# A change to a kernel

A Trainium2 kernel in Tile. Each change is traced through the code before it is run; then its result is given, and at the end why.

## The inputs

From the reference program:

~~~python
D_MODEL = 2048
BATCH = 1
SEQ = 256
DEPTH = 1
GRID_W = 64
CTX_LEN = 256
EPS = 1e-6
MLA_HEADS = 8
MLA_NOPE = 128
MLA_ROPE = 64
MLA_V = 128
MLA_Q_RANK = 512
MLA_KV_RANK = 512
MLA_SCALE = (MLA_NOPE + MLA_ROPE) ** -0.5
ROPE_BASE = 10000.0
NA_HEADS = 4
NA_HEAD_DIM = 128
NA_KH = 8
NA_KW = 16
NA_SCALE = NA_HEAD_DIM ** -0.5
FN_GROUPS = 4
FN_CH = 128
MLA_WIDTH = MLA_HEADS * MLA_V
NA_WIDTH = NA_HEADS * NA_HEAD_DIM
FN_WIDTH = FN_GROUPS * FN_CH
MIX_WIDTH = MLA_WIDTH + NA_WIDTH + FN_WIDTH
IN_SPLITS = (MLA_Q_RANK, MLA_KV_RANK, MLA_ROPE, NA_WIDTH, NA_WIDTH, NA_WIDTH, FN_WIDTH)
IN_COLS = sum(IN_SPLITS)
D_FF = 5632
CONV_W = 3
Q_BLOCK = 128
HEAD_DIM = 64
A_Q_HEADS = 16
A_KV_HEADS = 4
A_GROUP = A_Q_HEADS // A_KV_HEADS
WINDOW = 128
B_HEADS = 16
BLOCK = 128
D_FF_2 = ((8 * D_MODEL // 3 + 255) // 256) * 256
A_Q_W = A_Q_HEADS * HEAD_DIM
A_KV_W = A_KV_HEADS * HEAD_DIM
B_W = B_HEADS * HEAD_DIM
IN_WIDTH = sum(IN_SPLITS_2)
_drawn_inputs = setup_inputs
def setup_inputs(seed=0):
    out = dict(first_inputs(seed))
    for name, value in second_inputs(seed + 1).items():
        if name != "x":
            out[name + "_2"] = value
    return out
def setup_inputs(seed=0):
    import zlib
    import numpy as np
    out = dict(_drawn_inputs(seed))
    spreads = {}
    factors = {'g_attn': 7.577,
     'g_ffn': 3.292,
     'g_q': 8.0,
     'g_kv': 8.0,
     'na_rpb': 8.0,
     'conv_b': 4.058,
     'norm_mix_g_2': 5.144,
     'sink_logits_2': 17.777,
     'norm_ffn_g_2': 4.065,
     'norm_final_g_2': 7.653}
    for name, (base, spread) in spreads.items():
        noise = np.random.default_rng([zlib.crc32(name.encode()), seed]).standard_normal(out[name].shape)
        drawn = base * np.exp(spread * noise) if base else spread * noise
        out[name] = __import__('jax').numpy.asarray(drawn.astype(out[name].dtype))
    for name, factor in factors.items():
        out[name] = (out[name] * factor).astype(out[name].dtype)
    return out
~~~

## The kernel

This version passes the check below. Parts that the changes do not touch are left out, as marked.

~~~python
import numpy as np
import concourse.bass as bass
import concourse.tile as tile
from concourse import mybir
F32 = mybir.dt.float32
F32R = mybir.dt.float32r
AF = mybir.ActivationFunctionType
ALU = mybir.AluOpType
AX = mybir.AxisListType
PSUM = bass.MemoryType.PSUM
P = 128
T = 256
D = 2048
KD = D // P
EPS = 1e-6
NA_SCALE = 128 ** -0.5
MLA_SCALE = 192 ** -0.5
NEG = -1.0e30
HPAIRS = [(0, 4), (1, 5), (2, 6), (3, 7), (8, 12), (9, 13), (10, 14), (11, 15)]
C_ID, C_ONE, C_SEL = 0, 128, 256
C_PERS = 258
C_COS, C_SIN, C_ROT = 258, 514, 770
C_NA = 898
C_DFC, C_DFL, C_DSL = 962, 1218, 1730
# ... lines 25 to 27 left out
C_END = 3138
V_B = 0
V_GATTN, V_GFFN, V_GFIN, V_NMIX, V_NFFN, V_NFIN = 96, 112, 128, 144, 160, 176
V_GQ, V_GKV = 192, 196
V_CB = 200
V_CW = 288
V_END = 552
NMAN = 14
NWIN = 3
NX = 5
class Stream:
# ... lines 39 to 52 left out
        self.raw = {}
# ... lines 54 to 63 left out
        self.held = 0
        self.ready = {}
    @staticmethod
    def ring_of(tag):
        return "win" if tag == "win1" else "raw"
    def pump_dma(self):
        while self.u_dma < len(self.units) and (self.prev[self.u_dma] is None or self.free[self.prev[self.u_dma]]):
            u = self.u_dma
            tag, ap, n, cuts = self.units[u]
            ring = self.ring_of(tag)
            t = self.rawp[ring].tile([P, 1024 if ring == "win" else 2048], F32, tag=ring, name=f"raw{u}", bufs=self.nraw[ring])
            self.nc.sync.dma_start(t[:, :n], ap)
            self.raw[u] = t
            self.u_dma += 1
    def release(self, u):
        self.free[u] = True
        del self.raw[u]
        self.pos += 1
        self.pump_dma()
    def pump(self):
        self.pump_dma()
        while self.pos < len(self.ops):
# ... lines 86 to 89 left out
            if kind == "split":
                if self.s_split >= self.s_take + self.la:
                    break
                hi = self.hip.tile([P, 1024], F32R, tag="hi", name=f"hi{self.s_split}")
                lo = self.lop.tile([P, 1024], F32R, tag="lo", name=f"lo{self.s_split}")
# ... lines 95 to 99 left out
                if last:
                    self.release(u)
                else:
                    self.pos += 1
            elif kind == "auto":
                self.auto(raw)
                self.release(u)
            else:
                break
    def take(self, tag, n=1):
        self.unhold()
        self.held = n - 1
        s = self.s_take
        assert self.subtag[s] == tag, (tag, self.subtag[s])
        self.s_take += 1
        self.pump()
        if n == 1:
            return self.ready.pop(s)
        return [self.ready.pop(s + i) for i in range(n)]
    def unhold(self):
        self.s_take += self.held
        self.held = 0
        self.pump()
    def take_raw(self, tag):
        self.pump()
        kind, u, a, b, last = self.ops[self.pos]
        assert kind == tag, (kind, tag)
        return self.raw[u]
    def done_raw(self):
        self.release(self.ops[self.pos][1])
        self.pump()
def plan(a):
    units = []
    def add(tag, ap, cuts):
        units.append((tag, ap, cuts[-1] if cuts else ap.shape[-1], cuts))
    H2 = (0, 1024, 2048)
    HQ = (0, 768, 1408)
    mods = [a["wmt"][i] for i in range(64)]
    def mod(n, tag="auto"):
        for _ in range(n):
            units.append((tag, mods.pop(0), 2048, None))
    for kt in range(KD):
        add("wma", a["wma"][kt, 0], None)
# ... lines 143 to 146 left out
    add("kr", a["wkr"], H2)
    mod(1)
    for tag, n, m in (("f", 4, 1), ("qn", 4, 1), ("kn", 4, 4), ("vn", 4, 4)):
        for i in range(n):
            add(tag, a["w" + tag][i], H2)
            if m == 4:
                mod(2)
            elif i % 2:
                mod(1)
    for i in range(3):
        add("uq", a["wuq"][i], H2)
        mod(2 if i else 1)
    for i in range(4):
        add("ukv", a["wukv"][i], H2)
        mod(2 if i < 2 else 1)
    mod(NMAN, "man")
    for i in range(16):
        add("out", a["wout"][i], H2)
        if i % 2 and i < 12:
            mod(1)
    def f1(p):
        add("up", a["wup"][2 * p], H2)
        add("up", a["wup"][2 * p + 1], H2)
    def d1(q):
        for ct in range(16):
            add("down", a["wdown"][q, ct], HQ)
    for i in range(22):
        f1(i)
        if mods and i > 5:
            mod(1)
    assert not mods
    for q in range(4):
# ... lines 179 to 189 left out
    def f2(p):
        add("fin", a["wfin"][2 * p], H2)
        add("fin", a["wfin"][2 * p + 1], H2)
    def d2(q):
        for ct in range(16):
            add("fdn", a["wfdn"][q, ct], HQ)
# ... lines 196 to 202 left out
def emit(tc, nc, a, dump=lambda name, t: None):
    V, S, PE = nc.vector, nc.scalar, nc.tensor
    open_pools = []
    def pool(name, bufs=1, side="left", space=None):
        kw = dict(name=name, bufs=bufs, reuse_waits="tile")
        if space is not None:
            kw["space"] = space
        else:
            kw["side"] = side
        cm = tc.tile_pool(**kw)
        p = cm.__enter__()
        open_pools.append(cm)
        p_cm[id(p)] = cm
        return p
    p_cm = {}
    def close(p):
        cm = p_cm.pop(id(p))
        open_pools.remove(cm)
        cm.__exit__(None, None, None)
    def mm(out, l, r, start, stop, **kw):
        PE.matmul(out, l, r, start=start, stop=stop, **kw)
    def mm3(out, wh, wl, xh, xl, first, last, **kw):
        PE.matmul(out, wh, xh, start=first, stop=False, **kw)
        PE.matmul(out, wh, xl, start=False, stop=False, **kw)
        PE.matmul(out, wl, xh, start=False, stop=last, **kw)
    cpool = pool("const")
    wraw = pool("wraw", 4)
# ... lines 230 to 232 left out
    def bg(n=1):
        while n > 0 and bgq:
            try:
                next(bgq[0])
                n -= 1
            except StopIteration:
                bgq.pop(0)
    def bg_all():
        while bgq:
            bg(1)
    def pipe(tasks, lag=(0, 2, 3)):
        n = len(tasks)
        for tick in range(n + lag[-1]):
            for j in reversed(range(len(lag))):
                t = tick - lag[j]
                if 0 <= t < n:
                    tasks[t][j]()
            yield
    cst = cpool.tile([P, C_PERS], F32, name="cst")
    nc.gpsimd.dma_start(cst, a["cst"][:, 0:C_PERS])
# ... lines 253 to 255 left out
    vec = cpool.tile([P, V_END], F32, name="vec")
    nc.gpsimd.dma_start(vec, a["vec"])
    sinks = cpool.tile([P, 16], F32, name="sinks")
    nc.gpsimd.dma_start(sinks, a["sinks"].partition_broadcast(P))
    modc = cpool.tile([P, 64], F32, name="modc")
    small = pool("small", 4)
    keep = pool("keep")
    K8 = keep.tile([P, 8, T], F32R, name="K8")
    def rsqrt_tok(acc, ntt, psp, pstag, name):
        pm = psp.tile([P, 512], F32, tag=pstag, name=f"pm_{name}")
        for t in range(ntt):
            mm(pm[:, t:t + 1], acc[:, t * P:(t + 1) * P], ones[:, 0:1], True, True)
        return pm
    def rsqrt_of(src, n, inv_dim, y):
        m = small.tile([P, 4], F32, tag="rs_m", name="rs_m")
        s = small.tile([P, 4], F32, tag="rs_s", name="rs_s")
        t = small.tile([P, 4], F32, tag="rs_t", name="rs_t")
        m, s, t = m[:, :n], s[:, :n], t[:, :n]
        V.tensor_scalar(m, src, inv_dim, EPS, op0=ALU.mult, op1=ALU.add)
        S.activation(s, m, AF.Sqrt)
        V.reciprocal(y, s)
        V.tensor_tensor(t, y, y, ALU.mult)
        V.tensor_tensor(t, t, m, ALU.mult)
        V.tensor_scalar(t, t, -0.5, 1.5, op0=ALU.mult, op1=ALU.add)
        V.tensor_tensor(y, y, t, ALU.mult)
    def diag_tok(y, ntt):
        dgs = []
        for t in range(ntt):
            dg = small.tile([P, P], F32, tag="rs_d", name="rs_d", bufs=2)
            V.tensor_scalar(dg, ident, y[:, t:t + 1], None, op0=ALU.mult)
            dgs.append(dg)
        return dgs
    def bcast_diag(dgs, pb):
        for t, dg in enumerate(dgs):
            mm(pb[:, t * P:(t + 1) * P], ones, dg, True, True)
    def bcast_tok(y, ntt, psp, pstag, name):
        pb = psp.tile([P, 512], F32, tag=pstag, name=f"pb_{name}")
        for t in range(0, ntt, 2):
            bcast_diag(diag_tok(y[:, t:t + 2], 2), pb[:, t * P:])
        return pb[:, :ntt * P]
    def norm_rows(acc, rb, psp, pstag, wp):
        ps = psp.tile([P, 512], F32, tag=pstag, name="ps_nr")[:, 0:T]
        mm(ps, ones, acc, True, True)
        m = wp.tile([P, T], F32, tag="nr_m", name="nr_m", bufs=1)
        t = wp.tile([P, T], F32, tag="nr_t", name="nr_t", bufs=1)
        V.tensor_scalar(m, ps, 1.0 / D, EPS, op0=ALU.mult, op1=ALU.add)
        S.activation(rb, m, AF.Abs_reciprocal_sqrt)
        V.tensor_tensor(t, rb, m, ALU.mult)
        V.scalar_tensor_tensor(t, t, -0.5, rb, op0=ALU.mult, op1=ALU.mult)
        V.scalar_tensor_tensor(rb, t, 1.5, rb, op0=ALU.add, op1=ALU.mult)
    nmod = [0]
    def mod_mac(raw):
        i = nmod[0]
        nmod[0] += 1
        V.tensor_tensor_reduce(raw, raw, sb, 1.0, 0.0, ALU.mult, ALU.add, modc[:, i:i + 1])
    def mod_step():
        mod_mac(ws.take_raw("man"))
        ws.done_raw()
    sbp = pool("sbp", side="right")
    sb = sbp.tile([P, D], F32, name="sb")
    hp = pool("hp")
    Hh = hp.tile([P, KD, 512], F32R, name="Hh")
    Hl = hp.tile([P, KD, 512], F32R, name="Hl")
    xp = pool("xp", side="right")
    xc = xp.tile([P, KD, 512], F32, name="xc")
    s1 = pool("s1", 2, side="right")
    ws = Stream(nc, plan(a), {"raw": wraw, "win": s1}, whi, wlo, {"raw": 4, "win": NWIN}, 3, lambda raw: mod_mac(raw))
    cvt = s1.tile([P, KD, 2], F32, name="cvt", bufs=1)
    nc.sync.dma_start(cvt, a["cvt"])
    s32 = s1.tile([P, KD, 32], F32, name="s32", bufs=1)
# ... lines 326 to 333 left out
    pcq = [psA.tile([P, 2, 256], F32, tag=f"cq{i}", name=f"pcq{i}") for i in range(2)]
    pckv = [psA.tile([P, 512], F32, tag=f"ck{i}", name=f"pck{i}") for i in range(4)]
    def g1a_q(k):
        hi, lo = wk[0] = ws.take("win1")
        for j in range(4):
            o = pcq[j // 2][:, j % 2]
            for n, (l, r) in enumerate(((hi, Hh), (hi, Hl), (lo, Hh))):
                mm(o, l[:, j * P:(j + 1) * P], r[:, k, 0:T], k == 0 and j % 2 == 0 and n == 0,
                   k == KD - 1 and n == 2, skip_group_check=True)
    def g1a_kv(k, js=range(4)):
        hi, lo = wk[0]
        for j in js:
            mm3(pckv[j], hi[:, 512 + j * P:640 + j * P], lo[:, 512 + j * P:640 + j * P], Hh[:, k], Hl[:, k],
                k == 0, k == KD - 1)
    wk = [None]
    def gemv(kt, half, gps):
        raw = ws.take_raw("wma")
        for kk8 in range(8):
            kk = half * 8 + kk8
            c = kk % 4
            mm(gps[32 * c:32 * c + 32, :], s32[:, kk, :], raw[:, kk8 * 256:(kk8 + 1) * 256],
               kk < 4, kk >= 12, tile_position=(0, 32 * c))
        ws.done_raw()
    def gemv_out(gps):
        gsb = s1.tile([P, 256], F32, tag="gsb", name="gsb")
        V.tensor_copy(gsb, gps)
        return gsb
    def gemv_bank():
        return psG.tile([P, 256], F32, tag="g", name="gps")
    accx = s1.tile([P, 512], F32, name="accx", bufs=1)
    for k in range(KD):
        if k == 0:
            S.activation(accx, xc[:, 0], AF.Square)
        else:
            sq = s1.tile([P, 512], F32, tag="h", name="sq")
# ... lines 369 to 374 left out
    yx = small.tile([P, 4], F32, name="yx", bufs=1)
    pm = rsqrt_tok(accx, 4, psS, "s", "x")
    rsqrt_of(pm[:, 0:4], 4, 1.0 / D, yx)
    rxb = s1.tile([P, 512], F32, name="rxb", bufs=1)
    S.copy(rxb, bcast_tok(yx, 4, psS, "s", "x"))
    b1 = s1.tile([P, 16], F32, name="b1", bufs=1)
    V.tensor_scalar(b1, vec[:, V_B + 16:V_B + 32], 1.0, None, op0=ALU.add)
    for kt in range(KD):
# ... lines 383 to 393 left out
        sps = psS.tile([P, 512], F32, tag="s", name="sps")
        mm(sps[:, 0:2], gsb[:, 0:128], sel, True, True)
        mm(sps[:, 2:4], gsb[:, 128:256], sel, True, True)
        ab = s1.tile([P, 4], F32, tag="ab", name="ab")
# ... lines 398 to 400 left out
        t = s1.tile([P, 512], F32, tag="h", name="xr")
# ... lines 402 to 418 left out
    kr = s2a.tile([P, 512], F32, name="kr")
    qn = s2a.tile([P, 4, T], F32, name="qn")
    kn = s2a.tile([P, 4, 512], F32, name="kn")
    vn = s2a.tile([P, 4, 512], F32, name="vn")
    rqb = s2a.tile([P, T], F32, name="rqb")
    rkb = s2a.tile([P, 512], F32, name="rkb")
    rkt = s2a.tile([P, 8], F32, name="rkt")
    s2b = pool("s2b", side="right")
    cqh, cql = K8[:, 0:4], K8[:, 4:8]
    ckh = s2b.tile([P, 4, 512], F32R, name="ckh")
    ckl = s2b.tile([P, 4, 512], F32R, name="ckl")
    s2f = pool("s2f", side="right")
    fT = s2f.tile([P, 4, T], F32, name="fT")
    rope = s2f.tile([P, 640], F32, name="rope")
# ... lines 433 to 435 left out
    accq = s2w.tile([P, T], F32, name="accq")
    acck = s2w.tile([P, 512], F32, name="acck")
    lat = [x for k in range(4) for x in ((pcq[k // 2][:, k % 2], cqh[:, k], cql[:, k], accq, V_GQ + k, T, k),
                                         (pckv[k], ckh[:, k], ckl[:, k], acck, V_GKV + k, 512, k))]
    for src, h, l, acc, v0, n, k in lat:
        g = vec[:, v0:v0 + 1]
        S.activation(h, src, AF.Identity, scale=g)
        V.scalar_tensor_tensor(l, src, g, h.bitcast(F32), op0=ALU.mult, op1=ALU.subtract)
    for src, h, l, acc, v0, n, k in lat:
        if k == 0:
            S.activation(acc, src, AF.Square)
        else:
            sq = s2w.tile([P, 512], F32, tag="sq", name="sq2", bufs=2)
# ... lines 449 to 456 left out
    def latent_norms():
        pm = pss.tile([P, 512], F32, tag="s", name="pmq")
# ... lines 459 to 463 left out
        rsqrt_of(pm[:, 4:6], 2, 1.0 / 512, rkt[:, 4:6])
        yield
        d = diag_tok(rkt[:, 0:2], 2)
        yield
        pb = pss.tile([P, 512], F32, tag="s", name="pb_q")
        bcast_diag(d, pb)
        S.mul(rqb, pb[:, 0:T], MLA_SCALE)
        d = diag_tok(rkt[:, 2:4], 2)
        yield
        pb = pss.tile([P, 512], F32, tag="s", name="pb_k")
        bcast_diag(d, pb)
        d = diag_tok(rkt[:, 4:6], 2)
        yield
        bcast_diag(d, pb[:, T:])
        S.copy(rkb, pb)
        yield
    bgq.append(latent_norms())
    def unit_T(ps, tag, xh, xl, nk=16, cuts=(8, 16), n1=T, hook=0):
        k = 0
        for c in cuts:
            hi, lo = ws.take(tag)
            base = k
            while k < c:
                j = k - base
                h, l = (xh[k], xl[k]) if isinstance(xh, list) else (xh[:, k, 0:n1], xl[:, k, 0:n1])
                mm3(ps, hi[:, j * P:(j + 1) * P], lo[:, j * P:(j + 1) * P], h, l, k == 0, k == nk - 1)
                k += 1
            bg(hook)
    def gbank(name):
        return psg.tile([P, 512], F32, tag="g", name=name)
    ps = gbank("ps_kr")
    unit_T(ps, "kr", Hh, Hl, n1=512)
    S.copy(kr, ps)
    bg()
    for i in range(4):
# ... lines 499 to 502 left out
        if i % 2:
            S.copy(fT[:, i - 1:i + 1], ps.rearrange("p (a t) -> p a t", a=2))
    for i in range(4):
        if i % 2 == 0:
# ... lines 507 to 511 left out
    for i in range(4):
        ps = gbank("ps_kn")
        unit_T(ps, "kn", Hh, Hl, n1=512)
        S.copy(kn[:, i], ps)
    pv = [pss.tile([P, 512], F32, tag="s", name=f"pv{t}") for t in range(3)]
    pv.append(pso.tile([P, 512], F32, tag="o", name="pv3"))
    for i in range(4):
        for c in range(2):
            hi, lo = ws.take("vn")
            for kk in range(2):
                k = 4 * i + 2 * c + kk
                for t in range(4):
                    for n, (l, r) in enumerate(((Hh, hi), (Hh, lo), (Hl, hi))):
                        mm(pv[t], l[:, k, t * P:(t + 1) * P], r[:, kk * 512:(kk + 1) * 512], k == 0 and n == 0,
                           k == 15 and n == 2)
    for t in range(4):
        if t % 2:
            S.copy(vn[:, t], pv[t])
        else:
            V.tensor_copy(vn[:, t], pv[t])
    bg_all()
# ... lines 533 to 541 left out
    qno = s3o.tile([P, 8, T], F32, name="qno")
    qro = s3o.tile([P, 4, T], F32, name="qro")
    kno = s3o.tile([P, 8, 512], F32, name="kno")
    kro = s3o.tile([P, 512], F32, name="kro")
    vm = s3o.tile([P, 4, 1024], F32, name="vm")
    bm = s3o.tile([P, 2, 4, 256], F32, name="bm")
    nc.gpsimd.dma_start(bm, a["nab"])
    mna = s3o.tile([P, 64], F32, name="mna")
# ... lines 550 to 554 left out
    def split_out(ps_ap, h, l, eng_hi=None):
        S.copy(h, ps_ap)
        V.tensor_tensor(l, ps_ap, h.bitcast(F32), ALU.subtract)
    fp = pool("fp", 2)
    dft = fp.tile([P, 1280], F32, name="dft", bufs=1)
    nc.gpsimd.dma_start(dft, a["cst"][:, C_DFC:C_DFC + 1280])
    wfn = fp.tile([P, 4, P], F32, name="wfn", bufs=1)
# ... lines 562 to 565 left out
    def rotate(src, dst, psp, tag):
        pr = psp.tile([P, 512], F32, tag=tag, name="pr")
        mm(pr[:, 0:T], rotm, src, True, True)
        t1 = fp.tile([P, T], F32, tag="rt", name="rt")
        V.tensor_tensor(t1, pr[:, 0:T], sinb, ALU.mult)
        V.tensor_tensor(dst, src, cosb, ALU.mult)
        V.tensor_tensor(dst, dst, t1, ALU.add)
    def fourier(g):
        st = {}
        def a0():
            pa = pss.tile([P, 2, 256], F32, tag="s", name="pfa")
            for t in range(2):
                mm(pa[:, t], fT[:, g, t * P:(t + 1) * P], dfc, True, True)
            sA = fp.tile([P, 2, 256], F32, tag="fa", name="fa")
            S.copy(sA, pa)
            st["a"] = sA
        def a1():
            sA = st["a"]
            pb = pss.tile([P, 512], F32, tag="s", name="pfb")
            for t in range(2):
                mm(pb[:, 0:T], sA[:, t, 0:128], dfl[:, t], t == 0, False)
                mm(pb[:, 0:T], sA[:, t, 128:256], dsl[:, t], False, t == 1)
            sB = fp.tile([P, T], F32, tag="fb", name="fb")
            V.tensor_copy(sB, pb[:, 0:T])
            st["b"] = sB
        def a2():
            pc = pso.tile([P, 512], F32, tag="o", name="pfc")
            mm(pc[:, 0:T], wfn[:, g], st["b"], True, True)
            split_out(pc[:, 0:T], K8[:, g], K8[:, 4 + g])
        return [a0, a1, a2]
    def krope():
        rotate(kr[:, 0:T], kro[:, 0:T], pso, "o")
        S.copy(kro[:, T:512], kr[:, T:512])
        yield
    bgq.append(krope())
    def bc2(x, n=2):
        return x.unsqueeze(1).to_broadcast([P, n, x.shape[-1]])
    def gate2(ps):
        return ps.rearrange("p (a t) -> p a t", a=2)
# ... lines 605 to 620 left out
    def qrope():
        for j in range(4):
            src = fp.tile([P, T], F32, tag="rsrc", name="rsrc")
            S.copy(src, qro[:, j])
            rotate(src, qro[:, j], pso, "o")
            yield
    bgq.append(qrope())
    bgq.append(pipe([fourier(g) for g in range(4)], (0, 1, 2)))
# ... lines 629 to 643 left out
    onh = opn.tile([P, 4, T], F32R, name="onh")
    onl = opn.tile([P, 4, T], F32R, name="onl")
# ... lines 646 to 648 left out
    def softmax_task(score, bias, mac, vsrc, h, oh, ol, qb, st):
        def f0():
            ps = pss.tile([P, 512], F32, tag="s", name="ps_s")
# ... lines 652 to 654 left out
            nm = small.tile([P, 1], F32, tag="nm", name="nm")
            V.reduce_max(nm, ps, axis=AX.X, negate=True)
            pr = s4.tile([P, 512], F32, tag="p", name="p")
            sm = small.tile([P, 1], F32, tag="sm", name="sm")
# ... lines 659 to 661 left out
            rs = small.tile([P, 1], F32, tag="rsm", name="rsm")
# ... lines 663 to 665 left out
        def f1():
            pt = psg.tile([P, 4, P], F32, tag="g", name="ps_t")
            for k in range(4):
                PE.transpose(pt[:, k], st["p", qb][:, k * P:(k + 1) * P], ident)
            if qb == 0:
                st["pt"] = s4.tile([P, 4, T], F32, tag="pt", name="pt", bufs=2)
            S.copy(st["pt"][:, :, qb * P:(qb + 1) * P], pt)
        def f2():
            if qb == 0:
                return
            o = pso.tile([P, 512], F32, tag="o", name="ps_o")
            for k in range(4):
                mm(o[:, 0:T], vsrc[:, k, h * P:(h + 1) * P], st["pt"][:, k], k == 0, k == 3)
            split_out(o[:, 0:T], oh, ol)
# ... lines 680 to 684 left out
            def score(ps, h=h, qb=qb):
                mm(ps, qn[:, h, qb * P:(qb + 1) * P], kn[:, h], True, True)
# ... lines 687 to 690 left out
            def score(ps, h=h, qb=qb):
                o = 64 * (h % 2)
                mm(ps, qno[:, h, qb * P:(qb + 1) * P], kno[:, h], True, False)
                mm(ps, qro[o:o + 64, h // 2, qb * P:(qb + 1) * P], kro[o:o + 64], False, True)
# ... lines 695 to 716 left out
    X = xres.tile([P, KD, T], F32, name="X")
    for q in range(4):
        nc.gpsimd.dma_start(X[:, 4 * q:4 * q + 4], a["xc"][q][:, :, 0:T])
    acc1 = xres.tile([P, T], F32, name="acc1")
    acc2 = xres.tile([P, T], F32, name="acc2")
    rb = xres.tile([P, T], F32, name="rb")
    rtok = xres.tile([P, 8], F32, name="rtok")
    gt1 = xres.tile([P, 16], F32, name="gt1")
    A2 = xres.tile([P, 16], F32, name="A2")
    B2 = xres.tile([P, 16], F32, name="B2")
    gt2 = xres.tile([P, 16], F32, name="gt2")
# ... lines 728 to 730 left out
    HXh = hx.tile([P, KD, T + 2], F32R, name="HXh")
    HXl = hx.tile([P, KD, T + 2], F32R, name="HXl")
# ... lines 733 to 736 left out
    def accum_sq(acc, src, first, wp, scale=None):
        if first:
            S.activation(acc, src, AF.Square, **({} if scale is None else {"scale": scale}))
        else:
            sq = wp.tile([P, T], F32, tag="sq", name="sq5")
            S.activation(sq, src, AF.Square, **({} if scale is None else {"scale": scale}))
            V.tensor_tensor(acc, acc, sq, ALU.add)
    first = [psg.tile([P, 512], F32, tag="g", name="ps_out") for _ in range(2)]
    for half in range(2):
        for ct in range(4):
            hi, lo = ws.take("out")
            o = first[ct // 2][:, (ct % 2) * T:(ct % 2 + 1) * T]
            for j in range(8):
                k = 8 * half + j
                for n, (w, x) in enumerate(((hi, 0), (hi, 1), (lo, 0))):
                    mm(o, w[:, j * P:(j + 1) * P], o16[x][k], half == 0 and ct % 2 == 0 and j == 0 and n == 0,
                       half == 1 and j == 7 and n == 2, skip_group_check=True)
    for ct in range(16):
        if ct < 4:
            ps = first[ct // 2]
        else:
            if ct % 2 == 0:
                ps = psg.tile([P, 512], F32, tag="g", name="ps_out")
            unit_T(ps[:, (ct % 2) * T:(ct % 2 + 1) * T], "out", o16[0], o16[1])
        for c in (ct - 1, ct) if ct % 2 else ():
            V.scalar_tensor_tensor(X[:, c], ps[:, (c % 2) * T:(c % 2 + 1) * T], gt1[:, c:c + 1], X[:, c],
                                   op0=ALU.mult, op1=ALU.add)
            g = A2[:, c:c + 1]
            S.activation(HXh[:, c, 0:T], X[:, c], AF.Identity, scale=g)
            V.scalar_tensor_tensor(HXl[:, c, 0:T], X[:, c], g, HXh[:, c, 0:T].bitcast(F32), op0=ALU.mult, op1=ALU.subtract)
            accum_sq(acc1, X[:, c], c == 0, w5)
        if ct == 11:
            V.tensor_tensor(B2, modc[:, 32:48], vec[:, V_B + 48:V_B + 64], ALU.add)
            b2 = B2.unsqueeze(2).to_broadcast([P, KD, 2])
            S.copy(HXh[:, :, T:T + 2], b2)
            V.tensor_tensor(HXl[:, :, T:T + 2], b2, HXh[:, :, T:T + 2].bitcast(F32), ALU.subtract)
    dump("X1", X)
    close(w5)
# ... lines 775 to 777 left out
    def norm_tok(acc, y):
        pm = rsqrt_tok(acc, 2, pss, "s", "n")
        rsqrt_of(pm[:, 0:2], 2, 1.0 / D, y)
    hp2 = pool("hp2", side="right")
    Hh = hp2.tile([P, KD, T], F32R, name="Hh2")
    Hl = hp2.tile([P, KD, T], F32R, name="Hl2")
    ap0 = pool("actp0", side="right")
    w6 = pool("w6", 2, side="right")
    def make_h():
        norm_rows(acc1, rb, pss, "s", w6)
        yield
        ht = {}
        for k in range(KD + 1):
            if k < KD:
                ht[k] = w6.tile([P, T], F32, tag="ht", name="ht")
                V.scalar_tensor_tensor(ht[k], X[:, k], A2[:, k:k + 1], rb, op0=ALU.mult, op1=ALU.mult)
                S.activation(Hh[:, k], ht[k], AF.Identity, bias=B2[:, k:k + 1])
            if k:
                j = k - 1
                V.scalar_tensor_tensor(Hl[:, j], ht[j], B2[:, j:j + 1], Hh[:, j].bitcast(F32), op0=ALU.add, op1=ALU.subtract)
            yield
    acts = {}
    aps = [ap0]
    def act_tiles(q):
        if q not in acts:
            pl = aps[q % 2]
            ah = pl.tile([P, 11, T], F32R, tag="ah", name=f"ah{q}")
            al = pl.tile([P, 11, T], F32R, tag="al", name=f"al{q}")
            acts[q] = (ah, al)
        return acts[q]
    def ffn1_pair(p):
        q, j = divmod(p, 11)
        ah, al = act_tiles(q)
        u = w6.tile([P, 2, T], F32, tag="u", name="u")
        if p < NX:
            v = w6.tile([P, 2, T], F32, tag="v", name="v", bufs=1)
            cc = small.tile([P, 2], F32, tag="cc", name="cc", bufs=2)
            pp = (pss, pso, psg)[p % 3]
            ps = [pp.tile([P, 512], F32, tag="sog"[p % 3], name="ps_up0") for i in range(2)]
            for i in range(2):
                unit_T(ps[i][:, 0:T + 2], "up", HXh, HXl, n1=T + 2, hook=1)
            for i in range(2):
                V.tensor_tensor(v[:, i], ps[i][:, 0:T], rb, ALU.mult)
                S.copy(cc[:, i:i + 1], ps[i][:, T:T + 1])
                S.activation(v[:, i], v[:, i], AF.Identity, bias=cc[:, i:i + 1])
            ps = v
        else:
            ps = psg.tile([P, 2, T], F32, tag="g", name="ps_up")
            for i in range(2):
                unit_T(ps[:, i], "up", Hh, Hl)
        for i in range(2):
            col = 44 * i + p
            cw = [vec[:, V_CW + 88 * r + col:V_CW + 88 * r + col + 1] for r in range(3)]
            S.activation(u[:, i], ps[:, i], AF.Identity, bias=vec[:, V_CB + col:V_CB + col + 1], scale=cw[1])
            V.scalar_tensor_tensor(u[:, i, 1:T], ps[:, i, 0:T - 1], cw[0], u[:, i, 1:T], op0=ALU.mult, op1=ALU.add)
            V.scalar_tensor_tensor(u[:, i, 0:T - 1], ps[:, i, 1:T], cw[2], u[:, i, 0:T - 1], op0=ALU.mult, op1=ALU.add)
        sg = w6.tile([P, T], F32, tag="sg", name="sg")
        S.activation(sg, u[:, 0], AF.Silu)
        t = w6.tile([P, T], F32, tag="ht", name="at")
        V.tensor_tensor(t, sg, u[:, 1], ALU.mult)
        S.copy(ah[:, j], t)
        V.tensor_tensor(al[:, j], t, ah[:, j].bitcast(F32), ALU.subtract)
    def down1(q, last_fn):
        ah, al = act_tiles(q)
        for ct in range(16):
            if ct % 2 == 0:
                ps = psg.tile([P, 2, T], F32, tag="g", name="ps_dn")
            unit_T(ps[:, ct % 2], "down", ah, al, nk=11, cuts=(6, 11))
            for c in (ct - 1, ct) if ct % 2 else ():
                V.scalar_tensor_tensor(X[:, c], ps[:, c % 2], gt2[:, c:c + 1], X[:, c], op0=ALU.mult, op1=ALU.add)
                if last_fn:
                    last_fn(c)
    gg = xres.tile([P, 16], F32, name="gg")
    V.tensor_tensor(gg, vec[:, V_GFIN:V_GFIN + 16], vec[:, V_NMIX:V_NMIX + 16], ALU.mult)
    def finish1(ct):
        accum_sq(acc1, X[:, ct], ct == 0, w6)
        accum_sq(acc2, X[:, ct], ct == 0, w6, scale=vec[:, V_GFIN + ct:V_GFIN + ct + 1])
        g = gg[:, ct:ct + 1]
        S.activation(Hh[:, ct], X[:, ct], AF.Identity, scale=g)
        V.scalar_tensor_tensor(Hl[:, ct], X[:, ct], g, Hh[:, ct].bitcast(F32), op0=ALU.mult, op1=ALU.subtract)
    bgq.append(make_h())
    for p in range(22):
        ffn1_pair(p)
        if p == NX - 1:
            bg_all()
            close(hx)
            aps.append(pool("actp1"))
    V.tensor_tensor(gt2, modc[:, 48:64], vec[:, V_B + 80:V_B + 96], ALU.add)
    for q in range(4):
        down1(q, finish1 if q == 3 else None)
        for p in range(11 * (q + 2), min(11 * (q + 3), 44)):
            ffn1_pair(p)
    dump("X2", X)
    close(w6)
# ... lines 872 to 874 left out
    def norms2():
# ... lines 876 to 882 left out
        d = diag_tok(rtok[:, 2:4], 2)
        yield
        pb = pso.tile([P, 512], F32, tag="o", name="pb_n2")
        bcast_diag(d, pb)
        S.copy(rb, pb[:, 0:T])
        d = diag_tok(rtok[:, 0:2], 2)
        yield
        pb = pso.tile([P, 512], F32, tag="o", name="pb_n1")
        bcast_diag(d, pb)
        S.copy(r1b, pb[:, 0:T])
        yield
    bgq.append(norms2())
    bq = pool("bq", side="right")
    qb_ = bq.tile([P, 8, T], F32, name="qb")
    kb_ = bq.tile([P, 8, T], F32, name="kb")
    vb_ = bq.tile([P, 2, 1024], F32, name="vb")
    oap = pool("oap", side="right")
    oah = K8
    oal = oap.tile([P, 8, T], F32R, name="oal")
# ... lines 902 to 909 left out
    gap = c8.tile([P, 16, T], F32, name="ga")
    w8 = pool("w8", 2)
    aq = pool("aq")
    qa_ = aq.tile([P, 8, T], F32, name="qa")
    ka_ = sb[:, 1024:1536].rearrange("p (c t) -> p c t", t=T)
    va_ = sb[:, 1536:2048].rearrange("p (c t) -> p c t", t=T)
    def resid2():
        for ct in range(16):
            V.scalar_tensor_tensor(X[:, ct], X[:, ct], vec[:, V_GFIN + ct:V_GFIN + ct + 1], r1b, op0=ALU.mult, op1=ALU.mult)
            if ct % 4 == 3:
                yield
    def proj_T(tag, n, dst, scale=None):
        for i in range(n):
            if i % 2 == 0:
                ps = psg.tile([P, 512], F32, tag="g", name="ps_" + tag)
            unit_T(ps[:, (i % 2) * T:(i % 2 + 1) * T], tag, Hh, Hl)
            bg(1)
            if i % 2:
                if scale is None:
                    V.tensor_tensor(dst[:, i - 1:i + 1], gate2(ps), bc2(rb), ALU.mult)
                else:
                    V.scalar_tensor_tensor(dst[:, i - 1:i + 1], gate2(ps), scale, bc2(rb), op0=ALU.mult, op1=ALU.mult)
    def proj_N(tag, ncol, nu, dst, c0):
        nk = 16 // nu
        if ncol == 512:
            pn = [psg.tile([P, 512], F32, tag="g", name="ps_" + tag) for t in range(2)]
        else:
            one = psg.tile([P, 512], F32, tag="g", name="ps_" + tag)
# ... lines 938 to 951 left out
    def win_task(j, half, st):
# ... lines 953 to 957 left out
        def f0():
            ps = pss.tile([P, 512], F32, tag="s", name="ps_w")
# ... lines 960 to 962 left out
            s = w8.tile([P, 384], F32, tag="e0", name="sw")
            V.scalar_tensor_tensor(s, d3, slope, ps[:, 0:384], op0=ALU.mult, op1=ALU.add)
            m = small.tile([P, 2], F32, tag="wm", name="wm")
# ... lines 966 to 968 left out
            sm = small.tile([P, 2], F32, tag="wsm", name="wsm")
            S.activation(s[:, 0:128], s[:, 0:128], AF.Exp, bias=m[:, 0:1], accum_out=sm[:, 0:1])
            S.activation(s[:, 128:384], s[:, 128:384], AF.Exp, bias=m[:, 1:2], accum_out=sm[:, 1:2])
            es = small.tile([P, 2], F32, tag="wes", name="wes")
# ... lines 973 to 978 left out
        def f1():
            pt = pss.tile([P, 512], F32, tag="s", name="ps_wt")
            for b in range(3):
                PE.transpose(pt[:, b * P:(b + 1) * P], st["s", half][:, b * P:(b + 1) * P], ident)
            t = w8.tile([P, 384], F32, tag="e1", name="pw")
            S.copy(t, pt[:, 0:384])
            st["t", half] = t
        def f2():
            if half == 0:
                st["o"] = pso.tile([P, 512], F32, tag="o", name="ps_wo")
            t = st["t", half]
            po = st["o"][o:o + 64]
            v = [va_[:, b, kv * 64:kv * 64 + 64] for b in range(2)]
            mm(po[:, 0:128], v[0], t[:, 0:128], True, True, tile_position=(0, o))
            mm(po[:, 128:256], v[0], t[:, 128:256], True, False, tile_position=(0, o))
            mm(po[:, 128:256], v[1], t[:, 256:384], False, True, tile_position=(0, o))
            if half:
                split_out(st["o"][:, 0:T], oah[:, j], oal[:, j])
        return [f0, f1, f2]
    def diag(x):
        return x.rearrange("p (b t) -> p b t", t=128)[:, 0:3:2]
    def stick_task(j, half, st):
        h = 2 * j + half
        o = 64 * half
        def f0():
            z = pss.tile([P, 512], F32, tag="s", name="ps_z")
            st["z", half] = z
            mm(z[:, 0:256], kb_[o:o + 64, j, 0:128], qb_[o:o + 64, j], True, True)
            mm(z[:, 256:384], kb_[o:o + 64, j, 128:256], qb_[o:o + 64, j, 128:256], False, True, skip_group_check=True)
            e = w8.tile([P, 384], F32, tag="e0", name="ez")
            S.activation(e, z[:, 0:384], AF.Abs)
            S.activation(e, e, AF.Exp, scale=-1.0)
            S.activation(e, e, AF.Ln, bias=1.0)
            V.scalar_tensor_tensor(e, z[:, 0:384], 0.0, e, op0=ALU.max, op1=ALU.add)
            V.tensor_tensor(diag(e), diag(e), bc2(m01), ALU.mult)
            st["e", half] = e
        def f1():
            z, e = st["z", half], st["e", half]
            mm(z[:, 0:256], tri, e[:, 0:256], False, True, skip_group_check=True)
            mm(z[:, 256:384], tri, e[:, 256:384], False, True, skip_group_check=True)
            mm(z[:, 128:256], neg1, e[:, 256:384], False, True, skip_group_check=True)
            zd = diag(z[:, 0:384])
            V.tensor_tensor(zd, zd, bc2(mneg), ALU.add)
            t = w8.tile([P, 384], F32, tag="e1", name="at8")
            S.activation(t, z[:, 0:384], AF.Exp)
            st["t", half] = t
        def f2():
            if half == 0:
                st["o"] = pso.tile([P, 512], F32, tag="o", name="ps_so")
            t = st["t", half]
            po = st["o"][o:o + 64]
            mm(po[:, 0:256], vb_[:, 0, h * 64:h * 64 + 64], t[:, 0:256], True, False, tile_position=(0, o))
            mm(po[:, 128:256], vb_[:, 1, h * 64:h * 64 + 64], t[:, 256:384], False, True, tile_position=(0, o))
            if half:
                split_out(st["o"][:, 0:T], obh[:, j], obl[:, j])
        return [f0, f1, f2]
    def pair_tasks(fn):
        ts = []
        for j in range(8):
            st = {}
            ts += [fn(j, 0, st), fn(j, 1, st)]
        return ts
# ... lines 1041 to 1053 left out
    obh = obp.tile([P, 8, T], F32R, name="obh")
    obl = obp.tile([P, 8, T], F32R, name="obl")
    bgq.append(pipe(pair_tasks(stick_task)))
    bgq.append(resid2())
    proj_N("vb", 512, 4, vb_, 512)
    for i in range(16):
        if i % 2 == 0:
            ps = psg.tile([P, 512], F32, tag="g", name="ps_ga")
        unit_T(ps[:, (i % 2) * T:(i % 2 + 1) * T], "ga", Hh, Hl)
        if i % 2:
            V.tensor_tensor(gap[:, i - 1:i + 1], gate2(ps), bc2(rb), ALU.mult)
        bg(1)
    bg_all()
# ... lines 1067 to 1070 left out
    for i in range(16):
        pg = psg.tile([P, 512], F32, tag="g", name="ps_gb")
        unit_T(pg[:, 0:T], "gb", Hh, Hl)
        sgb = w8.tile([P, T], F32, tag="e0", name="sgb")
        V.tensor_tensor(sgb, pg[:, 0:T], rb, ALU.mult)
        S.activation(sgb, sgb, AF.Sigmoid)
        py = psg.tile([P, 2, T], F32, tag="g", name="ps_y")
# ... lines 1078 to 1081 left out
        t = w8.tile([P, T], F32, tag="e1", name="mg")
# ... lines 1083 to 1089 left out
    for k in range(KD):
        S.copy(Hh[:, k], gap[:, k])
        V.tensor_tensor(Hl[:, k], gap[:, k], Hh[:, k].bitcast(F32), ALU.subtract)
    close(w8)
    close(c8)
    hp3 = pool("hp3")
    H3h = hp3.tile([P, KD, T], F32R, name="H3h")
    H3l = hp3.tile([P, KD, T], F32R, name="H3l")
    w9 = pool("w9", 2)
    for ct in range(16):
        if ct % 2 == 0:
            ps = psg.tile([P, 2, T], F32, tag="g", name="ps_out2")
        unit_T(ps[:, ct % 2], "out2", Hh, Hl)
        if ct % 2:
            V.tensor_tensor(X[:, ct - 1:ct + 1], ps, X[:, ct - 1:ct + 1], ALU.add)
        for c in (ct - 1, ct) if ct % 2 else ():
            accum_sq(acc1, X[:, c], c == 0, w9)
            g = vec[:, V_NFFN + c:V_NFFN + c + 1]
            S.activation(H3h[:, c], X[:, c], AF.Identity, scale=g)
            V.scalar_tensor_tensor(H3l[:, c], X[:, c], g, H3h[:, c].bitcast(F32), op0=ALU.mult, op1=ALU.subtract)
    dump("X3", X)
    close(w9)
    close(hp2)
    aps = [pool(f"actp2{i}", side="right") for i in range(2)]
    w6 = pool("w62", 2, side="right")
    acts = {}
    def ffn2_pair(p):
        q, j = divmod(p, 11)
        ah, al = act_tiles(q)
        ps = psg.tile([P, 2, T], F32, tag="g", name="ps_fin")
        for i in range(2):
            unit_T(ps[:, i], "fin", H3h, H3l)
        if p == 0:
            norm_rows(acc1, rb, pso, "o", w6)
        u = w6.tile([P, 2, T], F32, tag="u", name="u2")
        V.tensor_tensor(u, ps, bc2(rb), ALU.mult)
        sg = w6.tile([P, T], F32, tag="sg", name="sg2")
        S.activation(sg, u[:, 0], AF.Silu)
        t = w6.tile([P, T], F32, tag="ht", name="at2")
        V.tensor_tensor(t, sg, u[:, 1], ALU.mult)
        S.copy(ah[:, j], t)
        V.tensor_tensor(al[:, j], t, ah[:, j].bitcast(F32), ALU.subtract)
    def down2(q):
        ah, al = act_tiles(q)
        for ct in range(16):
            if ct % 2 == 0:
                ps = psg.tile([P, 2, T], F32, tag="g", name="ps_dn2")
            unit_T(ps[:, ct % 2], "fdn", ah, al, nk=11, cuts=(6, 11))
            if ct % 2:
                V.tensor_tensor(X[:, ct - 1:ct + 1], ps, X[:, ct - 1:ct + 1], ALU.add)
                if q == 3:
                    accum_sq(acc1, X[:, ct - 1], ct == 1, w6)
                    accum_sq(acc1, X[:, ct], False, w6)
    for p in range(22):
        ffn2_pair(p)
    for q in range(4):
        down2(q)
        for p in range(11 * (q + 2), min(11 * (q + 3), 44)):
            ffn2_pair(p)
    dump("X4", X)
    norm_rows(acc1, rb, pso, "o", w6)
    for ct in range(16):
        V.scalar_tensor_tensor(X[:, ct], X[:, ct], vec[:, V_NFIN + ct:V_NFIN + ct + 1], rb, op0=ALU.mult, op1=ALU.mult)
        if ct % 4 == 3:
            nc.sync.dma_start(a["out"][:, ct - 3:ct + 1], X[:, ct - 3:ct + 1])
    for p in (w6, aps[1], aps[0], hp3):
        close(p)
    while open_pools:
        open_pools.pop().__exit__(None, None, None)
def constants():
# ... lines 1160 to 1183 left out
    c[:, C_NA:C_NA + 64] = np.tile(np.where(ok, 0.0, NEG), (2, 1))
# ... lines 1185 to 1201 left out
def layout(x, c, ctx, c_ctx, w_mod, b_mod, g_attn, g_ffn, w_in, g_q, w_uq, g_kv, w_ukv, na_rpb, w_fnet,
           w_out, w_up, conv_w, conv_b, w_down, g_final, norm_mix_g_2, w_in_2, sink_logits_2,
           w_branch_a_2, w_branch_b_2, w_out_2, norm_ffn_g_2, w_ffn_in_2, w_ffn_down_2, norm_final_g_2):
    A = np.ascontiguousarray
    def cols(w):
        k, n = w.shape
        return A(w.reshape(k // P, P, n // P, P).transpose(2, 1, 0, 3)).reshape(n // P, P, k)
    def wide(w, nc_, nk):
        k, n = w.shape
        v = w.reshape(k // (nk * P), nk, P, n // nc_, nc_).transpose(3, 0, 2, 1, 4)
        return A(v).reshape(-1, P, nk * nc_)
    def feat(v):
        return v.reshape(-1, P).T
# ... lines 1215 to 1250 left out
    def quarters(w):
        return A(w.reshape(4, 11, P, 16, P).transpose(0, 3, 2, 1, 4)).reshape(4, 16, P, 1408)
# ... lines 1253 to 1277 left out
def kernel(**inputs):
# ... lines 1279 to 1282 left out
    aps = {n: nc.dram_tensor(n + "_in", v.shape, mybir.dt.from_np(v.dtype), kind="ExternalInput").ap()
           for n, v in arrays.items()}
    aps["out"] = nc.dram_tensor("out_0", (P, KD, T), F32, kind="ExternalOutput").ap()
# ... lines 1286 to 1292 left out
~~~

## The check

Each version is built for the chip and then run in the instruction-level simulator with its race detector on. The run must end, and the outputs must be finite and agree with the reference within bounds. A version can fail by a data race, a semaphore race, a deadlock, NaN or inf, wrong values, a read of memory that it has not written, or a refusal by the build. The simulator fills memory that was never written with NaN and refuses most reads of bytes that still belong to an earlier tile. Tile gives a tile its slot at its first write; tiles of one tag take their slots in the order in which the code first writes them, while other ready work may be reordered; a deadlock over slots is found when the kernel is built.

## Change 1, to the kernel above

~~~diff
--- before.py
+++ after.py
@@ -155,14 +155,13 @@
                 mod(1)
     for i in range(3):
         add("uq", a["wuq"][i], H2)
-        mod(2 if i else 1)
     for i in range(4):
         add("ukv", a["wukv"][i], H2)
-        mod(2 if i < 2 else 1)
+        mod(1 if i else 0)
     mod(NMAN, "man")
     for i in range(16):
         add("out", a["wout"][i], H2)
-        if i % 2 and i < 12:
+        if i < 12 and i % 6 != 5:
             mod(1)
     def f1(p):
         add("up", a["wup"][2 * p], H2)
@@ -240,6 +239,16 @@
     def bg_all():
         while bgq:
             bg(1)
+    evq = []
+    def step():
+        for g in list(evq):
+            try:
+                next(g)
+            except StopIteration:
+                evq.remove(g)
+    def step_all():
+        while evq:
+            step()
     def pipe(tasks, lag=(0, 2, 3)):
         n = len(tasks)
         for tick in range(n + lag[-1]):
@@ -488,6 +497,7 @@
                 h, l = (xh[k], xl[k]) if isinstance(xh, list) else (xh[:, k, 0:n1], xl[:, k, 0:n1])
                 mm3(ps, hi[:, j * P:(j + 1) * P], lo[:, j * P:(j + 1) * P], h, l, k == 0, k == nk - 1)
                 k += 1
+            step()
             bg(hook)
     def gbank(name):
         return psg.tile([P, 512], F32, tag="g", name=name)
@@ -805,38 +815,46 @@
             al = pl.tile([P, 11, T], F32R, tag="al", name=f"al{q}")
             acts[q] = (ah, al)
         return acts[q]
-    def ffn1_pair(p):
+    def ffn1_evac(p, ps, pre):
         q, j = divmod(p, 11)
         ah, al = act_tiles(q)
         u = w6.tile([P, 2, T], F32, tag="u", name="u")
-        if p < NX:
+        if pre:
             v = w6.tile([P, 2, T], F32, tag="v", name="v", bufs=1)
             cc = small.tile([P, 2], F32, tag="cc", name="cc", bufs=2)
+            for i in range(2):
+                V.tensor_tensor(v[:, i], ps[i][:, 0:T], rb, ALU.mult)
+                S.copy(cc[:, i:i + 1], ps[i][:, T:T + 1])
+            yield
+            for i in range(2):
+                S.activation(v[:, i], v[:, i], AF.Identity, bias=cc[:, i:i + 1])
+            ps = v
+        cw = [[vec[:, c:c + 1] for c in range(V_CW + 44 * i + p, V_END, 88)] for i in range(2)]
+        for i in range(2):
+            S.activation(u[:, i], ps[:, i], AF.Identity, bias=vec[:, V_CB + 44 * i + p:V_CB + 44 * i + p + 1], scale=cw[i][1])
+        for i in range(2):
+            V.scalar_tensor_tensor(u[:, i, 1:T], ps[:, i, 0:T - 1], cw[i][0], u[:, i, 1:T], op0=ALU.mult, op1=ALU.add)
+            V.scalar_tensor_tensor(u[:, i, 0:T - 1], ps[:, i, 1:T], cw[i][2], u[:, i, 0:T - 1], op0=ALU.mult, op1=ALU.add)
+        yield
+        sg = w6.tile([P, T], F32, tag="sg", name="sg")
+        S.activation(sg, u[:, 0], AF.Silu)
+        t = w6.tile([P, T], F32, tag="ht", name="at")
+        V.tensor_tensor(t, sg, u[:, 1], ALU.mult)
+        yield
+        S.copy(ah[:, j], t)
+        V.tensor_tensor(al[:, j], t, ah[:, j].bitcast(F32), ALU.subtract)
+    def ffn1_pair(p):
+        if p < NX:
             pp = (pss, pso, psg)[p % 3]
             ps = [pp.tile([P, 512], F32, tag="sog"[p % 3], name="ps_up0") for i in range(2)]
             for i in range(2):
                 unit_T(ps[i][:, 0:T + 2], "up", HXh, HXl, n1=T + 2, hook=1)
-            for i in range(2):
-                V.tensor_tensor(v[:, i], ps[i][:, 0:T], rb, ALU.mult)
-                S.copy(cc[:, i:i + 1], ps[i][:, T:T + 1])
-                S.activation(v[:, i], v[:, i], AF.Identity, bias=cc[:, i:i + 1])
-            ps = v
         else:
             ps = psg.tile([P, 2, T], F32, tag="g", name="ps_up")
             for i in range(2):
                 unit_T(ps[:, i], "up", Hh, Hl)
-        for i in range(2):
-            col = 44 * i + p
-            cw = [vec[:, V_CW + 88 * r + col:V_CW + 88 * r + col + 1] for r in range(3)]
-            S.activation(u[:, i], ps[:, i], AF.Identity, bias=vec[:, V_CB + col:V_CB + col + 1], scale=cw[1])
-            V.scalar_tensor_tensor(u[:, i, 1:T], ps[:, i, 0:T - 1], cw[0], u[:, i, 1:T], op0=ALU.mult, op1=ALU.add)
-            V.scalar_tensor_tensor(u[:, i, 0:T - 1], ps[:, i, 1:T], cw[2], u[:, i, 0:T - 1], op0=ALU.mult, op1=ALU.add)
-        sg = w6.tile([P, T], F32, tag="sg", name="sg")
-        S.activation(sg, u[:, 0], AF.Silu)
-        t = w6.tile([P, T], F32, tag="ht", name="at")
-        V.tensor_tensor(t, sg, u[:, 1], ALU.mult)
-        S.copy(ah[:, j], t)
-        V.tensor_tensor(al[:, j], t, ah[:, j].bitcast(F32), ALU.subtract)
+        evq.append(ffn1_evac(p, ps, p < NX))
+        step()
     def down1(q, last_fn):
         ah, al = act_tiles(q)
         for ct in range(16):
@@ -860,6 +878,7 @@
         ffn1_pair(p)
         if p == NX - 1:
             bg_all()
+            step_all()
             close(hx)
             aps.append(pool("actp1"))
     V.tensor_tensor(gt2, modc[:, 48:64], vec[:, V_B + 80:V_B + 96], ALU.add)
@@ -868,6 +887,7 @@
         for p in range(11 * (q + 2), min(11 * (q + 3), 44)):
             ffn1_pair(p)
     dump("X2", X)
+    step_all()
     close(w6)
     for p in reversed(aps):
         close(p)
@@ -1113,22 +1133,27 @@
     aps = [pool(f"actp2{i}", side="right") for i in range(2)]
     w6 = pool("w62", 2, side="right")
     acts = {}
-    def ffn2_pair(p):
+    def ffn2_evac(p, ps):
         q, j = divmod(p, 11)
         ah, al = act_tiles(q)
+        u = w6.tile([P, 2, T], F32, tag="u", name="u2")
+        V.tensor_tensor(u, ps, bc2(rb), ALU.mult)
+        sg = w6.tile([P, T], F32, tag="sg", name="sg2")
+        S.activation(sg, u[:, 0], AF.Silu)
+        yield
+        t = w6.tile([P, T], F32, tag="ht", name="at2")
+        V.tensor_tensor(t, sg, u[:, 1], ALU.mult)
+        S.copy(ah[:, j], t)
+        yield
+        V.tensor_tensor(al[:, j], t, ah[:, j].bitcast(F32), ALU.subtract)
+    def ffn2_pair(p):
         ps = psg.tile([P, 2, T], F32, tag="g", name="ps_fin")
         for i in range(2):
             unit_T(ps[:, i], "fin", H3h, H3l)
         if p == 0:
             norm_rows(acc1, rb, pso, "o", w6)
-        u = w6.tile([P, 2, T], F32, tag="u", name="u2")
-        V.tensor_tensor(u, ps, bc2(rb), ALU.mult)
-        sg = w6.tile([P, T], F32, tag="sg", name="sg2")
-        S.activation(sg, u[:, 0], AF.Silu)
-        t = w6.tile([P, T], F32, tag="ht", name="at2")
-        V.tensor_tensor(t, sg, u[:, 1], ALU.mult)
-        S.copy(ah[:, j], t)
-        V.tensor_tensor(al[:, j], t, ah[:, j].bitcast(F32), ALU.subtract)
+        evq.append(ffn2_evac(p, ps))
+        step()
     def down2(q):
         ah, al = act_tiles(q)
         for ct in range(16):
~~~

### Trace

1. Hunks in order.
- `plan`: the `uq`/`ukv` mod counts and the `out` rule change; this moves `wmt` units inside the `raw` ring and moves the times when `modc` columns are written.
- `evq`, `step`, `step_all`: a new list of generators.
- `unit_T`: `step()` after each cut, before `bg(hook)`.
- `ffn1_pair` is split into matmuls plus generator `ffn1_evac`, touching tags `u`, `v`, `cc`, `sg`, `ht`, `ah`, `al`; `cw` is built by a `range`.
- `step_all()` before `close(hx)` and before `close(w6)`.
- `ffn2_pair` is split the same way into `ffn2_evac`.

2. Mod count. Let x be the mods added by left-out lines 143-146. Both versions give `kr` 1, `f` 2, `qn` 2, `kn` 8 and `vn` 8, which is 21. Before: `uq` 1+2+2=5, `ukv` 2+2+1+1=6, `man` 14, `out` 6, so 52+x. After: `uq` 0, `ukv` 0+1+1+1=3, `man` 14, `out` for i in 0-4 and 6-10, 10, so 48+x. The loop `if mods and i > 5` offers i=6..21, sixteen places. The remainder is 16-x, at most 16, so `assert not mods` holds for every x ≥ 0.

3. Are the `modc` columns there in time? `nmod` counts in order. `B2` reads `modc[:, 32:48]` at `ct == 11`, needing 48 macs. Before the `out` units 38+x are planned, and the mods after out 0-4 and 6-10 bring 48+x, all planned ahead of unit out 11. The stream consumes `ops` in order, so taking out 11 forces them; at x=0 this fits exactly. `gt2` reads `48:64` after pair 21. At x=0 the last mod follows `f1(21)`'s second unit. On the last `take` of that unit `s_take` is raised before `pump`, and `s_split` then equals `s_take` at least, below `s_take + la` with la 3 unless already ahead. So the pump runs past the last split to the `auto` op. Its raw tile depends only on a ring predecessor already released. `gt2` is emitted after.

4. `gt1` and `A2` are filled in left-out lines 728-736; those are not visible. By then 38+x mods are planned ahead of the first `out` unit, which covers columns 0-31 if those are the ones used.

5. Could the extra mods between out 0 and out 3 jam the four-slot `raw` ring? The first takes run `half` outside `ct`, which would matter if four raws were held at once. In the passing order out0, out1, mod, out2, out3, unit out3 already reuses out0's slot, so holding all four until second halves would already have blocked. Ops therefore run unit by unit, and extra mods only spread the ring.

6. Generator timing. A pair has two `unit_T` calls with two cuts each, so four `step()` calls, plus one after `append`. The preliminary evac has four segments: one at its own pair, the others at cuts 1, 2 and 3 of the next. The later form has three. Thus evac p is exhausted before evac p+1 begins; `evq` never holds two live ones.

7. Are PSUM banks held longer? In the `pre` form both reads of each `ps[i]` (`tensor_tensor` and `S.copy(cc...)`) are in segment one. In the other form the `u` activations and both `scalar_tensor_tensor` lines per i are also before the first yield. The ffn2 form reads `ps` in its first line. So nothing in a later segment reads PSUM, and the order inside a bank is tracked by Tile.

8. `cw`: for i=0, p=0 the range is 288, 376, 464, and 552 is excluded. For i=1, p=43 it is 375, 463, 551. Three entries each, equal to `V_CW + 88*r + col`. The operands are [P,1] slices as before, legal for both engines.

9. Tag `ht`, two slots, shared by `make_h` and the evac's `t`. Trace pair 0: its four hooks emit `norm_rows` and k=0,1,2. Pair 1, cut 1: segment two, then k=3 writes `ht[3]` and reads `ht[2]`. Cut 2: segment three writes `t` in the slot of `ht[2]`; then the hook writes `ht[4]` first and only after that emits `Hl[:, 3]`, the last reader of `ht[3]`. `t` is still unread; its readers come at cut 3. So three tiles want two slots: does this lock?

10. `ht[4]`'s write must wait for `ht[3]` or `t` to be released. The reader `Hl[:, 3]` needs `ht[3]`, `Hh[:, 3]` and `B2`, none of which depends on `ht[4]`. It is ready work on VectorE, and the scheduler may issue it ahead of a write that lacks a slot. `t`'s readers `S.copy(ah[:, j], t)` and the `al` subtraction likewise need neither. The order of first writes, `ht[3]`, `t`, `ht[4]`, is preserved. There is no cycle, only a shift in order; `ht[5]` then finds `t` read. The same shape recurs in pairs 2 to 4 while `make_h` runs, and closes likewise.

11. Other tags. `v` has one slot: evac p reads it in segment two, emitted before evac p+1 writes it. `u` and `sg` have two slots with one live evac. `cc` (bufs 2) is read in segment two.

12. Are `ah`/`al` complete before `down1` reads them? `down1(0)` reads quarter 0, p=0..10, finished long before; evac 21 (quarter 1, j=10) is finished inside its first three cuts. `down1(1)` reads quarter 1, while evac 32 (quarter 2) finishes there. Evac 43 finishes in `down1(2)`, before `down1(3)` reads quarter 3. Quarter 2 replaces quarter 0 in `aps[0]` only after `down1(0)` is emitted, so the release covers the reads. `act_tiles(1)` first runs at p=11, after `aps.append` at p=4.

13. Closes. At p=4 `bg_all()`, then `step_all()` finishes evac 4, then `close(hx)`; no evac touches `HXh`. `make_h` writes `rb` on the first hook, ahead of evac 0. `w6` and `acts` are rebound after the first FFN with `evq` empty.

14. FFN2. `norm_rows` for `rb` at p==0 precedes the `append`, so `u` multiplies by a written `rb`. `t` lives to segment three; no other `ht` user exists in `w62`. Evac 43 finishes in `down2(2)`, before `down2(3)` reads its quarter and before the last `norm_rows` rewrites `rb`.

15. Forecast: a pass. The riskiest new access is `t` in the two-slot `ht` tag across a `make_h` step; it closes because `Hl[:, j]` reads `ht[j]` without needing the new `ht[k]`. The remaining doubt is a builder that would not move that reader ahead, which would show as a deadlock at build time, and the unseen plan lines.

Verdict before the run: it passes the check (chance of passing: 77 in 100).

### Result

The version deadlocked.

~~~text
DeadlockException: Deadlock detected!
Tile raw144_4949 (needed by I-4950, InstDMACopy from kernel.py::75) is waiting for a slot of tag 'raw' of pool 'wraw' (bufs=4); all of that tag's slots are held by raw140_4635, raw141_4724, raw142_4794, raw143_4871.
Tile ht_4941 (needed by I-4942, InstTensorScalarPtr from kernel.py::803) is waiting for a slot of tag 'ht' (without tag= or offset=, a tile's tag is its name) of pool 'w6' (bufs=2); all of that tag's slots are held by at_4939, ht_4905.
If the tiles on a line above must be live at the same time, raise bufs= for their tag or give some of them another tag.
  line 1311, in kernel: with tile.TileContext(nc) as tc:
~~~

## Trying a fix

Step 9 found it; step 10 wrongly let `Hl[:, j]` overtake. `ht_4941` awaits a slot while `ht_4905` and `at_4939` hold both, their last readers being emitted later. `raw144_4949` is stuck behind. `make_h` must read `ht[k - 1]` before writing `ht[k]`, which takes no space.

~~~diff
--- before.py
+++ after.py
@@ -799,11 +799,11 @@
         ht = {}
         for k in range(KD + 1):
+            if k:
+                j = k - 1
+                V.scalar_tensor_tensor(Hl[:, j], ht[j], B2[:, j:j + 1], Hh[:, j].bitcast(F32), op0=ALU.add, op1=ALU.subtract)
             if k < KD:
                 ht[k] = w6.tile([P, T], F32, tag="ht", name="ht")
                 V.scalar_tensor_tensor(ht[k], X[:, k], A2[:, k:k + 1], rb, op0=ALU.mult, op1=ALU.mult)
                 S.activation(Hh[:, k], ht[k], AF.Identity, bias=B2[:, k:k + 1])
-            if k:
-                j = k - 1
-                V.scalar_tensor_tensor(Hl[:, j], ht[j], B2[:, j:j + 1], Hh[:, j].bitcast(F32), op0=ALU.add, op1=ALU.subtract)
             yield
     acts = {}
~~~

After every hook at most one `ht[k]` is unread. The evacuation's `t` takes the second slot, and the next hook frees `ht[k - 1]` before it writes `ht[k]`, so two slots are enough. The same operands are computed and no space is added. What remains is a later fault hidden by this build stop, in the `modc` timing that rests on unseen plan lines or in the second FFN; the printed code shows none. Chance of passing: 88 in 100.

The patched version passed the check.

The run confirms that emitting `Hl[:, j]` before the write of `ht[k]` lets two slots serve both users; the patched version was not run on a chip. The patch cures the fault for the check and keeps the whole change. It changes one order in `make_h`: the product for `ht[k]` no longer stands between the ScalarE write of `Hh[:, j]` and its reader. That `raw144_4949` is stuck behind the `ht` wait is likely; the message gives no such chain. In `w62` no `make_h` runs, so nothing there needs mending.

## Why change 1 failed

Tiles of one tag are first written in code order, and under `tc.manual_schedule()`, as in this kernel, at each such write the tiles whose last readers stand later on the same engine must leave a slot free. The slot count follows from the `ht` lines of `make_h` and `ffn1_evac`, the new `yield` between write and readers, and `step()` before `bg(hook)`. Before the change no `bg` stood between `t`'s write and its two readers, so at most two tiles of the tag were live at once: `ht[j]` with either `ht[k]` or `t`.

On a chip. The build stops while the instructions are being ordered, so no program exists and nothing reaches a chip.

The trace in hindsight. Step 10 went wrong. Step 9 had the exact trace: three tiles, two slots, the last reader of each held tile emitted later. Step 10 then wrote that `Hl[:, 3]` "is ready work on VectorE, and the scheduler may issue it ahead of a write that lacks a slot". Data independence of the reader was checked, but no line was found that releases a slot before the blocked write. Its remark that the shape recurs in pairs 2 to 4 is also one pair too many: the trip after `t`'s write in pair 4 is k=16, where `if k < KD` is false and no `ht` tile is written.

Step 15 rested its closing on the same assumption, though it named the right tag and the build-time deadlock as the remaining doubt. The patched version passed, so no second fault showed in the check.

To carry over. When a change splits a tile's write from its last read across a `yield`, count the live tiles of its tag at each first write of a tile of that tag in the gap, in code order, whichever code makes it; under `tc.manual_schedule()`, as in this kernel, a release that stands only after that write on the same engine should not be counted on, as this message shows.
